# A change to a kernel

A Trainium2 kernel in Tile for eight cores. Each change is traced through the code before it is run; then its result is given, and at the end why.

## The reference

~~~python
import jax, jax.numpy as jnp
from jax import lax
import numpy as np
D_MODEL = 1024
BATCH = 1
SEQ = 512
DEPTH = 2
N_MIXERS = 2
CHUNK = 64
RMS_EPS = 1e-6
RWKV_HEAD = 64
RWKV_HEADS = D_MODEL // RWKV_HEAD
DECAY_LORA = max(32, int(round(1.8 * D_MODEL ** 0.5 / 32)) * 32)
A_LORA = max(32, int(round(1.8 * D_MODEL ** 0.5 / 32)) * 32)
GATE_LORA = max(32, int(round(0.6 * D_MODEL ** 0.8 / 32)) * 32)
GN_EPS = 64e-5
N_SHIFT_MIX = 6
SGU_BLOCK = 128
D_SGU = D_MODEL
SGU_GROUPS = 8
SGU_GROUP_DIM = D_SGU // SGU_GROUPS
LN_EPS = 1e-5
D_FF = -(-8 * D_MODEL // (3 * 256)) * 256
N_A = (DEPTH + 1) // N_MIXERS + (0 if N_MIXERS == 2 else 0)
N_B = DEPTH // N_MIXERS
kernel_name = "rwkv7_sgu_interleaved_sandwich_trunk"
def _rmsnorm(x, g):
    x32 = x.astype(jnp.float32)
    y = x32 * lax.rsqrt(jnp.mean(x32 * x32, axis=-1, keepdims=True) + RMS_EPS)
    return (y * g.astype(jnp.float32)).astype(x.dtype)
def _token_shift(x):
    return jnp.pad(x[:, :-1], ((0, 0), (1, 0), (0, 0)))
def _rwkv7_scan(r, w, k, v, a, b):
    B, T, H, N = r.shape
    def step(S, inp):
        r_t, w_t, k_t, v_t, a_t, b_t = inp
        sa = jnp.einsum('bhij,bhj->bhi', S, a_t)
        S = (S * w_t[:, :, None, :]
             + sa[..., None] * b_t[:, :, None, :]
             + v_t[..., None] * k_t[:, :, None, :])
        y = jnp.einsum('bhij,bhj->bhi', S, r_t)
        return S, y
    xs = tuple(jnp.moveaxis(t, 1, 0) for t in (r, w, k, v, a, b))
    S0 = jnp.zeros((B, H, N, N), jnp.float32)
    _, y = lax.scan(step, S0, xs)
    return jnp.moveaxis(y, 0, 1)
def _rwkv7_time_mix(x, mix, w_rkv, w0, w1, w2, a0, a1, a2, g1, g2,
                    k_k, k_a, r_k, gn_w, gn_b, w_o):
    B, T, D = x.shape
    H, N = RWKV_HEADS, RWKV_HEAD
    f32 = jnp.float32
    xx = _token_shift(x) - x
    xs = x[None] + xx[None] * mix[:, None, None, :]
    r, k, v = jnp.einsum('cbtd,cde->cbte', xs[:3], w_rkv)
    xw, xa, xg = xs[3], xs[4], xs[5]
    w_raw = (w0 + jnp.tanh(xw @ w1) @ w2).astype(f32)
    w_log = -jax.nn.softplus(-w_raw) - 0.5
    decay = jnp.exp(-jnp.exp(w_log))
    a = jax.nn.sigmoid(a0 + (xa @ a1) @ a2)
    g = jax.nn.sigmoid(xg @ g1) @ g2
    heads = lambda t: t.reshape(B, T, H, N).astype(f32)
    kk = heads(k * k_k)
    kk = kk / jnp.maximum(jnp.sqrt(jnp.sum(kk * kk, axis=-1, keepdims=True)), 1e-12)
    k = k * (1.0 + (a - 1.0) * k_a)
    r_h, k_h, v_h, a_h = heads(r), heads(k), heads(v), heads(a)
    y = _rwkv7_scan(r_h, decay.reshape(B, T, H, N), k_h, v_h, -kk, kk * a_h)
    mu = jnp.mean(y, axis=-1, keepdims=True)
    var = jnp.mean(jnp.square(y - mu), axis=-1, keepdims=True)
    y = (y - mu) * lax.rsqrt(var + GN_EPS)
    y = y * gn_w.reshape(H, N).astype(f32) + gn_b.reshape(H, N).astype(f32)
    y = y + jnp.sum(r_h * k_h * r_k.astype(f32), axis=-1, keepdims=True) * v_h
    y = y.reshape(B, T, D).astype(x.dtype)
    return (y * g) @ w_o
def _sgu_mixer(x, w_in, b_in, ln_w, ln_b, ws, bs, w_out):
    B, T, D = x.shape
    h = jax.nn.gelu(x @ w_in + b_in, approximate=False)
    u, v = jnp.split(h, 2, axis=-1)
    v32 = v.astype(jnp.float32)
    mu = jnp.mean(v32, axis=-1, keepdims=True)
    var = jnp.mean(jnp.square(v32 - mu), axis=-1, keepdims=True)
    v = ((v32 - mu) * lax.rsqrt(var + LN_EPS) * ln_w.astype(jnp.float32)
         + ln_b.astype(jnp.float32)).astype(x.dtype)
    n_blk = T // SGU_BLOCK
    vb = v.reshape(B, n_blk, SGU_BLOCK, SGU_GROUPS, SGU_GROUP_DIM)
    chunk_id = jnp.arange(SGU_BLOCK) // CHUNK
    mask = chunk_id[None, :] <= chunk_id[:, None]
    ws_m = jnp.where(mask[None], ws, jnp.zeros((), ws.dtype))
    s = jnp.einsum('gij,bnjgc->bnigc', ws_m, vb) + bs.T[None, None, :, :, None]
    s = s.reshape(B, T, D_SGU)
    return (u * s) @ w_out
def _swiglu(x, w_gate, w_up, w_down):
    return (jax.nn.silu(x @ w_gate) * (x @ w_up)) @ w_down
def setup_float32(seed: int = 0) -> dict:
    key = jax.random.key(0)
    ks = jax.random.split(key, 32)
    D = D_MODEL
    nrm = lambda k, shape, scale: jax.random.normal(k, shape, jnp.float32) * scale
    return {
        "x": nrm(ks[0], (BATCH, SEQ, D), 1.0),
        "norm_gains": 1.0 + nrm(ks[1], (DEPTH, 4, D), 0.1),
        "rwkv_mix": jax.random.uniform(ks[2], (N_A, N_SHIFT_MIX, D), jnp.float32),
        "rwkv_w_rkv": nrm(ks[3], (N_A, 3, D, D), D ** -0.5),
        "rwkv_w0": jax.random.uniform(ks[4], (N_A, D), jnp.float32, -6.5, -1.5),
        "rwkv_w1": nrm(ks[5], (N_A, D, DECAY_LORA), D ** -0.5),
        "rwkv_w2": nrm(ks[6], (N_A, DECAY_LORA, D), 0.5 * DECAY_LORA ** -0.5),
        "rwkv_a0": nrm(ks[7], (N_A, D), 0.1),
        "rwkv_a1": nrm(ks[8], (N_A, D, A_LORA), D ** -0.5),
        "rwkv_a2": nrm(ks[9], (N_A, A_LORA, D), 0.5 * A_LORA ** -0.5),
        "rwkv_g1": nrm(ks[10], (N_A, D, GATE_LORA), D ** -0.5),
        "rwkv_g2": nrm(ks[11], (N_A, GATE_LORA, D), GATE_LORA ** -0.5),
        "rwkv_k_k": 0.85 + nrm(ks[12], (N_A, D), 0.05),
        "rwkv_k_a": 1.0 + nrm(ks[13], (N_A, D), 0.05),
        "rwkv_r_k": -0.04 + nrm(ks[14], (N_A, RWKV_HEADS, RWKV_HEAD), 0.02),
        "rwkv_gn_w": 1.0 + nrm(ks[15], (N_A, D), 0.1),
        "rwkv_gn_b": nrm(ks[16], (N_A, D), 0.02),
        "rwkv_w_o": nrm(ks[17], (N_A, D, D), D ** -0.5),
        "sgu_w_in": nrm(ks[18], (N_B, D, 2 * D_SGU), D ** -0.5),
        "sgu_b_in": nrm(ks[19], (N_B, 2 * D_SGU), 0.02),
        "sgu_ln_w": 1.0 + nrm(ks[20], (N_B, D_SGU), 0.1),
        "sgu_ln_b": nrm(ks[21], (N_B, D_SGU), 0.02),
        "sgu_ws": nrm(ks[22], (N_B, SGU_GROUPS, SGU_BLOCK, SGU_BLOCK), SGU_BLOCK ** -0.5),
        "sgu_bs": 1.0 + nrm(ks[23], (N_B, SGU_GROUPS, SGU_BLOCK), 0.1),
        "sgu_w_out": nrm(ks[24], (N_B, D_SGU, D), D_SGU ** -0.5),
        "ffn_w_gate": nrm(ks[25], (DEPTH, D, D_FF), D ** -0.5),
        "ffn_w_up": nrm(ks[26], (DEPTH, D, D_FF), D ** -0.5),
        "ffn_w_down": nrm(ks[27], (DEPTH, D_FF, D), D_FF ** -0.5),
    }
def reference_float32(x, norm_gains,
              rwkv_mix, rwkv_w_rkv, rwkv_w0, rwkv_w1, rwkv_w2, rwkv_a0, rwkv_a1, rwkv_a2,
              rwkv_g1, rwkv_g2, rwkv_k_k, rwkv_k_a, rwkv_r_k, rwkv_gn_w, rwkv_gn_b, rwkv_w_o,
              sgu_w_in, sgu_b_in, sgu_ln_w, sgu_ln_b, sgu_ws, sgu_bs, sgu_w_out,
              ffn_w_gate, ffn_w_up, ffn_w_down):
    for i in range(DEPTH):
        j = i // N_MIXERS
        h = _rmsnorm(x, norm_gains[i, 0])
        if i % N_MIXERS == 0:
            h = _rwkv7_time_mix(h, rwkv_mix[j], rwkv_w_rkv[j], rwkv_w0[j], rwkv_w1[j],
                                rwkv_w2[j], rwkv_a0[j], rwkv_a1[j], rwkv_a2[j], rwkv_g1[j],
                                rwkv_g2[j], rwkv_k_k[j], rwkv_k_a[j], rwkv_r_k[j],
                                rwkv_gn_w[j], rwkv_gn_b[j], rwkv_w_o[j])
        else:
            h = _sgu_mixer(h, sgu_w_in[j], sgu_b_in[j], sgu_ln_w[j], sgu_ln_b[j],
                           sgu_ws[j], sgu_bs[j], sgu_w_out[j])
        x = x + _rmsnorm(h, norm_gains[i, 1])
        h = _rmsnorm(x, norm_gains[i, 2])
        h = _swiglu(h, ffn_w_gate[i], ffn_w_up[i], ffn_w_down[i])
        x = x + _rmsnorm(h, norm_gains[i, 3])
    return x
_drawn_inputs = setup_float32
def setup_float32(seed=0):
    import zlib
    import numpy as np
    out = dict(_drawn_inputs(seed))
    spreads = {}
    factors = {'rwkv_w1': 3.001,
     'rwkv_w2': 2.974,
     'rwkv_gn_b': 2.967,
     'sgu_b_in': 4.129,
     'sgu_ln_b': 7.808}
    for name, (base, spread) in spreads.items():
        noise = np.random.default_rng([zlib.crc32(name.encode()), seed]).standard_normal(out[name].shape)
        drawn = base * np.exp(spread * noise) if base else spread * noise
        out[name] = __import__('jax').numpy.asarray(drawn.astype(out[name].dtype))
    for name, factor in factors.items():
        out[name] = (out[name] * factor).astype(out[name].dtype)
    return out
def setup_inputs():
    return {k: jnp.asarray(v).astype(jnp.bfloat16) for k, v in setup_float32(0).items()}
def reference(**inputs):
    out = reference_float32(**{k: v.astype(jnp.float32) for k, v in inputs.items()})
    return jax.tree.map(lambda v: v.astype(jnp.bfloat16), out)
~~~

## The kernel

This version passes the check below. Parts that the changes do not touch are left out, as marked.

~~~python
import math
import ml_dtypes
import numpy as np
from concourse import mybir
import concourse.bass as bass
F32 = mybir.dt.float32
BF = mybir.dt.bfloat16
AF = mybir.ActivationFunctionType
OP = mybir.AluOpType
ALL = ("core_a", "core_b", "hbm")
GROUPS = [list(range(8))]
def input_shard_spec():
    return {
# ... lines 14 to 25 left out
        "sgu_ln_w": (None, ALL),
# ... lines 27 to 33 left out
def kernel(tc, ins, outs):
    nc = tc.nc
    out = outs[0]
    V, S, PE, PL, SP = nc.vector, nc.scalar, nc.tensor, nc.gpsimd, nc.sync
    LAM = math.exp(-0.5)
    from contextlib import ExitStack
    with tc.sbuf_pool(name="sb", bufs=1) as pool, tc.psum_pool(name="ps", bufs=8) as pp, ExitStack() as es:
# ... lines 41 to 43 left out
        def sb(shape, dt=BF, name=None, tag=None):
            cnt[0] += 1
            name = name or f"t{cnt[0]}"
            return cur[0].tile(shape, dt, name=name, tag=tag or name)
        def keep(shape, dt=BF, name=None):
            return pool.tile(shape, dt, name=name)
        def ps(shape=(128, 512), dt=F32):
            cnt[0] += 1
            return pp.tile(list(shape), dt, name=f"ps{cnt[0]}", tag="ps")
        LNE, EXT, SIL, GEL = "natural_log_exp_and_others", "exp_and_others", "silu_and_others", "gelu_and_others"
        SETOF = {AF.Ln: (LNE,), AF.Exp: (LNE, EXT), AF.Tanh: (EXT,), AF.Silu: (SIL,), AF.Gelu: (GEL,)}
        tstate = {"set": None, "last": None, "pre": None}
        def nosync(a, b, why):
            tc.add_manual_dep(a.ins, b.ins.name, mybir.DependencyInfo(mybir.DependencyClass.NoSync, mybir.DependencyReason.DATA), reason=why)
        def table(name):
            p_ = S.preload_act_table_set(name)
            for q_ in tstate["last"] or []:
                nosync(p_, q_, "table order")
            tstate.update(set=name, last=[p_], pre=p_)
        def act(o, i, f, **kw):
            if f in SETOF and tstate["set"] not in SETOF[f]:
                table(SETOF[f][0])
            r_ = S.activation(o, i, f, **kw)
            if f in SETOF:
                nosync(r_, tstate["pre"], "table set")
                tstate["last"].append(r_)
            return r_
        sched = {mybir.EngineType.PE, mybir.EngineType.Activation, mybir.EngineType.DVE, mybir.EngineType.Pool}
        with tc.manual_schedule(engines=sched):
            ones = keep([128, 128], name="ones")
            V.memset(ones[:], 1.0)
            ident = keep([128, 128], name="ident")
            PL.affine_select(ident[:], ones[:], pattern=[[1, 128]], compare_op=OP.is_equal, fill=0.0, base=0, channel_multiplier=-1)
# ... lines 77 to 79 left out
            SP.dma_start(x_sb[:], ins["x"][0])
            rows = sb([14, 1024], name="rows")
            S.dma_start(rows[0:8, :], ins["norm_gains"].rearrange("i n d -> (i n) d"))
            SP.dma_start(rows[8:14, :], ins["rwkv_mix"][0])
# ... lines 84 to 86 left out
            S.dma_start(wl1[:], ins["rwkv_w1"][0].rearrange("(p k) e -> p k e", p=128))
            table(LNE)
            SP.dma_start(al1[:], ins["rwkv_a1"][0].rearrange("(p k) e -> p k e", p=128))
            SP.dma_start(gl1[:], ins["rwkv_g1"][0].rearrange("(p k) e -> p k e", p=128))
            wr = sb([128, 24, 128], name="wr")
            def load_wr(c):
                SP.dma_start(wr[:, c * 8:c * 8 + 8, :], ins["rwkv_w_rkv"][0, c].rearrange("(p k) e -> p k e", p=128))
# ... lines 94 to 96 left out
            for i, n in enumerate(["rwkv_w0", "rwkv_a0", "rwkv_k_k", "rwkv_k_a"]):
                SP.dma_start(vrow[i:i + 1, 0, :], ins[n][:, :])
            lvm = sb([128, 12, 64], name="lvm")
            wa2 = sb([128, 128], name="wa2")
            eps6 = keep([128, 1], F32, name="eps6")
# ... lines 102 to 115 left out
            zer = keep([128, 128], name="zer")
# ... lines 117 to 122 left out
            V.scalar_tensor_tensor(cen[:], blk[:], -1.0 / 64, ident[:], OP.mult, OP.add)
# ... lines 124 to 128 left out
            epsl = keep([128, 1], F32, name="epsl")
            V.memset(epsl[:], 1e-5)
# ... lines 131 to 143 left out
            SP.dma_start(lvm[:].rearrange("p a b -> p (a b)"), tabd[:])
            load_wr(0)
            SP.dma_start(wa2[0:64, :], ins["rwkv_w2"][0])
            SP.dma_start(wa2[64:128, :], ins["rwkv_a2"][0])
            id64 = lvm[:, 9, :]
            pid_s = SP.partition_id()
            g2 = sb([128, 2, 128], name="g2")
            def warm(n):
                pz_ = ps()
                for _ in range(n):
                    PE.matmul(pz_[:], lhsT=ones[:], rhs=wz[:], start=True, stop=True)
            warm(3)
# ... lines 156 to 161 left out
            def rstd_of(sq):
                pm = ps([128, 64])
                for k in range(8):
                    PE.matmul(pm[:], lhsT=ones[:], rhs=sq[:, k * 64:(k + 1) * 64], start=(k == 0), stop=(k == 7))
                ln = sb([128, 64], F32)
                act(ln[:], pm[:], AF.Ln, bias=eps6[:], scale=1.0 / 1024)
                rs = sb([128, 64], F32)
                act(rs[:], ln[:], AF.Exp, scale=-0.5)
                return rs[:].unsqueeze(1).to_broadcast([128, 8, 64])
            def prenorm(xT, i, n):
                sq = square_of(xT[:])
                xg = sb([128, 8, 64], F32)
                V.tensor_tensor(xg[:], v3(xT[:]), gain(i, n), OP.mult)
# ... lines 175 to 178 left out
            def postnorm(z, xT, i, n):
# ... lines 180 to 186 left out
                V.tensor_tensor(xn[:], t[:].rearrange("p k t -> p (k t)"), xT[:], OP.add)
                return xn
            def gather(dst, dst_all, src, pat):
                with tc.collective(replica_groups=GROUPS, shared_outs=[dst_all], sems=1) as cc:
                    (recv,) = cc.sems
                    inc = cc.remote_dma_broadcast_einops(dst, src, remote_sem=recv, repeat=pat)
                    cc.wait_inc(recv, inc, acquire=[dst_all])
# ... lines 194 to 198 left out
            px = [ps([128, 4, 64], BF) for _ in range(2)]
# ... lines 200 to 204 left out
            cols = keep([128, 8, 14], F32, name="cols")
            V.tensor_copy(cols[:], pc[:])
            def gain(i, n):
                return cols[:, :, i * 4 + n].unsqueeze(2).to_broadcast([128, 8, 64])
            def colb(m, n):
                return cols[:, :, 8 + m].unsqueeze(2).to_broadcast([128, 8, n])
# ... lines 211 to 231 left out
            table(EXT)
            for f in HF:
                V.tensor_tensor(dh[:, f, 0:65], hp[:, f, 0:65], hp[:, f, 1:66], OP.subtract)
            xT = keep([128, 512], F32, name="xT0")
# ... lines 236 to 241 left out
            def xs_of(eng, m):
                eng.tensor_tensor(xs[m][:], dh[:, :, 0:65], mixB[m][:, :, 0:65], OP.mult)
                eng.tensor_tensor(xs[m][:], xs[m][:], hp[:, :, 1:66], OP.add)
# ... lines 245 to 247 left out
            for f in range(2):
                V.tensor_tensor(xs1[f][:], xs1[f][:], hp[:, HF[f], 1:66], OP.add)
            V.tensor_tensor(dg5[:], dh[:, :, 0:65], mixB[5][:, :, 0:65], OP.mult)
            pl = [ps([128, 65]) for _ in range(3)]
# ... lines 252 to 257 left out
            vc = keep([128, 2, 16], F32, name="vc")
# ... lines 259 to 262 left out
            pk = [ps([128, 256]) for _ in range(2)]
# ... lines 264 to 268 left out
            with tc.collective(replica_groups=GROUPS, shared_outs=[xa1[0][:], xa1[1][:], lg[:], xa[0][:], lq[:], xa[2][:]], sems=6) as cc:
# ... lines 270 to 273 left out
                for f in range(2):
                    send(xa1[f][:], xs1[f][:], f, "R p k t -> S p k R t")
                V.tensor_tensor(xs[2][:], dh[:, :, 0:65], mixB[2][:, :, 0:65], OP.mult)
                V.tensor_tensor(xs[2][:], xs[2][:], hp[:, :, 1:66], OP.add)
                act(lh[:], pl[0][:], AF.Copy)
                send(lg[:], lh[:], 2, "R p t -> S p R t")
                PL.dma_start(wr[:, 16:24, :], ins["rwkv_w_rkv"][0, 2].rearrange("(p k) e -> p k e", p=128))
                SP.dma_start(g2[:, 0, :], ins["rwkv_g2"][0, 0:128, :])
                SP.dma_start(g2[0:32, 1, :], ins["rwkv_g2"][0, 128:160, :])
                for i, n in enumerate(["rwkv_gn_w", "rwkv_gn_b", "sgu_ln_w", "sgu_ln_b"]):
                    SP.dma_start(vrow[i:i + 1, 1, :], ins[n][:, :])
                SP.dma_start(vrow[4:5, 1, :], ins["rwkv_r_k"].rearrange("o h n -> o (h n)"))
                burow = keep([1, 128], name="burow")
                SP.dma_start(burow[:], ins["sgu_b_in"][:, bass.ds(pid_s * 128, 128)])
                act(vc[:, 0], vp[:], AF.Copy)
                act(lp[0:32, 1, :], pl[2][0:32, :], AF.Copy)
                gate_lora(1, 128, 0)
                act(lp[:, 0, :], pl[1][:], AF.Copy)
                send(xa[0][:], xs[0][:], 3, "R p k t -> S p k R t")
                send(lq[:], lp[:], 4, "R p c t -> S p c R t")
                send(xa[2][:], xs[2][:], 5, "R p k t -> S p k R t")
                for s_, inc, dst in pend:
                    cc.wait_inc(s_, inc, acquire=[dst])
            V.tensor_tensor(xa1[0][:, :, 1:8, 0], xa1[0][:, :, 1:8, 0], xa1[0][:, :, 0:7, 64], OP.add)
            for f in range(2):
                V.tensor_copy(v3(xT[:])[:, 4 * f:4 * f + 4], px[f][:])
            w0, a0, k_k, k_a = [vc[:, 0, i:i + 1] for i in range(4)]
            gn_w, gn_b, ln_w, ln_b, r_k = [vc[:, 1, i:i + 1] for i in range(5)]
# ... lines 302 to 310 left out
            V.tensor_scalar(oka[:], k_a, -0.5, 1.0, OP.mult, OP.add)
            V.tensor_tensor(xa1[1][:, :, 1:8, 0], xa1[1][:, :, 1:8, 0], xa1[1][:, :, 0:7, 64], OP.add)
            def m3(m):
                return m.unsqueeze(1).to_broadcast([128, 4, 64])
            HR = [slice(0, 64), slice(64, 128)]
            G2 = range(2)
            def fix(eng, t):
                eng.tensor_tensor(t[:, :, 1:8, 0], t[:, :, 1:8, 0], t[:, :, 0:7, 64], OP.add)
# ... lines 319 to 326 left out
            kkr, ksq, rnx, prn = ([None] * 2 for _ in range(4))
            en, kk, aen, ka, kb, kp, Kt, rt, pr, pv, vt = ([None] * 2 for _ in range(11))
            BI = [sb([128, 4, 2, 64], name=f"BI{g}") for g in G2]
            Bt = [BI[g][:, :, 0, :] for g in G2]
            for g in G2:
                PL.tensor_copy(BI[g][:, :, 1, :], id64.unsqueeze(1).to_broadcast([128, 4, 64]))
# ... lines 333 to 337 left out
            def pairs(dst, lhs, rhs, start=True):
                for c in range(4):
                    for r in HR:
                        PE.matmul(dst[r, c, :], lhsT=lhs(r, c), rhs=rhs(r, c), start=start, stop=True, skip_group_check=not start)
            for f, g in ((0, 0), (0, 1), (1, 0)):
                k_proj(f, g)
            V.tensor_tensor(lg[:, 1:8, 0], lg[:, 1:8, 0], lg[:, 0:7, 64], OP.add)
# ... lines 345 to 352 left out
            def th_w(g):
                act(sg[g][:], pwa[0][:, g * 256:g * 256 + 256], AF.Tanh, bias=w0h[:], scale=0.5)
            def th_a(g):
                act(ag[g][:], pwa[1][:, g * 256:g * 256 + 256], AF.Tanh, bias=a0h[:], scale=0.5)
            def kb_of(g):
                kb[g] = sb([128, 256])
                act(kb[g][:], pk[g][:], AF.Copy)
# ... lines 360 to 372 left out
            def spread(g):
                rnx[g] = sb([128, 2, 2, 64])
                V.tensor_copy(rnx[g][:], r4[g][:].unsqueeze(3).to_broadcast([128, 2, 2, 64]))
# ... lines 376 to 379 left out
            def decay_a(g):
                V.tensor_scalar(sg[g][:], sg[g][:], 1.0, None, OP.add)
            def decay_b(g):
                V.tensor_tensor_scan(cs[g][:], cmask[:], sg[g][:], 0.0, OP.mult, OP.add)
            X, XT, LT, pX, pXT, pLT, pL, pz, Z = ([None] * 2 for _ in range(9))
# ... lines 385 to 393 left out
            def exps(g):
                en[g] = sb([128, 256])
                act(en[g][:], cs[g][:], AF.Exp, scale=LAM / 2)
                act(ep[g][:, :, 1:65], v3(cs[g][:]), AF.Exp, scale=-LAM / 2)
# ... lines 398 to 400 left out
            def ab(g):
                aen[g] = sb([128, 256])
                V.scalar_tensor_tensor(aen[g][:], ag[g][:], 1.0, en[g][:], OP.add, OP.mult)
                V.tensor_tensor(Bt[g], v3(kk[g][:]), v3(aen[g][:]), OP.mult)
                V.tensor_tensor(At[g], v3(kk[g][:]), ep[g][:, :, 0:64], OP.mult)
            def kcopy(g):
                ka[g] = sb([128, 256])
                act(ka[g][:], ag[g][:], AF.Identity, scale=hka[:], bias=oka[:])
# ... lines 409 to 419 left out
            def init(g, mid=None):
# ... lines 421 to 428 left out
                V.tensor_tensor(X[g], X[g], m3(id64), OP.add)
            def zero(t):
                PE.matmul(t[:], lhsT=zer[:], rhs=cmask[:], start=True, stop=True, skip_group_check=True)
            def full(dst, lhs, rhs, start=False):
                PE.matmul(dst[:], lhsT=lhs, rhs=rhs, start=start, stop=True, skip_group_check=True)
# ... lines 434 to 436 left out
            def load_xt(g):
                full(pXT[g], ident[:], XT[g])
                XT[g] = sb([128, 4, 64], name=f"XTi_{g}")[:]
                act(XT[g], pXT[g][:], AF.Copy)
# ... lines 441 to 446 left out
            def z_mask(g, li):
                Z[g] = sb([128, 4, 64], name=f"Z{li}_{g}")
                V.tensor_tensor(Z[g][:], pz[g][:], m3(lvm[:, li, :]), OP.mult)
            def x_up(g, li):
                pairs(pX[g], lambda r, c: XT[g][r, c, :], lambda r, c: Z[g][r, c, :], start=False)
                X[g] = sb([128, 4, 64], name=f"X{li}_{g}")[:]
                act(X[g], pX[g][:], AF.Copy)
            def xt_up(g, li):
                XTo = XT[g]
                pairs(pXT[g], lambda r, c: Z[g][r, c, :], lambda r, c: XTo[r, c, :], start=False)
                XT[g] = sb([128, 4, 64], name=f"XT{li}_{g}")[:]
                act(XT[g], pXT[g][:], AF.Copy)
# ... lines 459 to 463 left out
            def evac(dst, lhs, rhs, mask=None, scale=None, defer=True):
                pt = ps([128, 4, 64])
                pairs(pt, lhs, rhs)
                if scale is not None:
                    act(dst, pt[:], AF.Copy, scale=scale)
# ... lines 469 to 479 left out
            def f_dg(g):
                PL.tensor_tensor(dg[g], ep[g][:, :, 64:65].to_broadcast([128, 4, 64]), m3(id64), OP.mult)
# ... lines 482 to 485 left out
            def f_vb(g):
# ... lines 487 to 489 left out
                act(f2(vt[g][:]), pv[g][:], AF.Copy)
# ... lines 491 to 496 left out
            def f_ra(g):
                act(RA[g], pL[g][:, :, 1, :], AF.Copy, scale=-1.0)
            def f_mq(g):
                pt = wide(Kt[g], ARD[g][:, :, 0:2])
                late.append(lambda: V.tensor_tensor(MQ[g][:], pt[:], lvm[:, 7:9, :].unsqueeze(1).to_broadcast([128, 4, 2, 64]), OP.mult))
            def f_pb(g):
                pt = wide(Bt[g], ARD[g][:, :, 1:3])
                act(BD[g], pt[:, :, 1, :], AF.Copy, scale=0.5)
# ... lines 505 to 507 left out
            def f_kd(g):
                evac(KD[g][:], lambda r, c: Kt[g][r, c, :], lambda r, c: dg[g][r, c, :], scale=1.0)
            def f_ru(g):
                evac(RU[g], lambda r, c: MT[g][r, c, :], lambda r, c: VV[g][r, c, :], scale=1.0)
# ... lines 512 to 515 left out
            def f_gg():
                act(gg[:], pg[0][:], AF.Copy, scale=0.5)
# ... lines 518 to 521 left out
            def gb_of(g):
                o = slice(g * 256, g * 256 + 256)
                late.append(lambda: V.tensor_tensor(gb[:, o], pb[g][:], f2(vt[g][:]), OP.mult))
                late.append(lambda: PL.tensor_scalar(gb[:, o], gb[:, o], gn_b, None, OP.add))
# ... lines 526 to 528 left out
            def late_cols(g):
                vp = ps([128, 16], BF)
                PE.transpose(vp[:], vrow[:, 1, :], ident[0:16, 0:16])
                act(vc[:, 1], vp[:], AF.Copy)
            def v_of(g, f):
# ... lines 534 to 536 left out
                if f == 1:
                    vt[g] = sb([128, 4, 64])
                    act(f2(vt[g][:]), pv[g][:], AF.Copy)
            ob = ones[:, 0:64].unsqueeze(1).to_broadcast([128, 8, 64])
# ... lines 541 to 565 left out
            pr = [ps([128, 256]) for _ in range(2)]
# ... lines 567 to 583 left out
            act(rt[0][:], pr[0][:], AF.Copy)
            act(gh[:, 0], lq[:, 0, :, 0:64], AF.Tanh, scale=0.5)
            act(gh[0:32, 1], lq[0:32, 1, :, 0:64], AF.Tanh, scale=0.5)
# ... lines 587 to 591 left out
            act(rt[1][:], pr[1][:], AF.Copy)
# ... lines 593 to 610 left out
            acc = dict(start=False, skip_group_check=True)
            def s_local(g):
                n = 4 - g
                pS[g] = ps([128, n, 64])
                PE.matmul(pS[g][:], lhsT=zer[:], rhs=cmask[:, 0:64 * n], start=True, stop=True, skip_group_check=True)
# ... lines 616 to 618 left out
            def half(g, li, fs, zm=True):
# ... lines 620 to 625 left out
                for f, *q in fs:
# ... lines 627 to 656 left out
            def wu(g):
                for f in range(2):
# ... lines 659 to 664 left out
                    else:
                        act(WU[g][:, 2:4], pt[:], AF.Copy)
# ... lines 667 to 673 left out
            def pg_add(g, f):
                fs = slice(2 * f, 2 * f + 2)
                V.tensor_tensor(PG[g][:, fs], pPG[g][:, fs], ARD[g][:, fs, 1:3], OP.add)
# ... lines 677 to 681 left out
            def y_zero(q):
                n = YG[q][1]
                pY[q] = ps([128, n, 64])
                PE.matmul(pY[q][:], lhsT=zer[:], rhs=wz[:, 0:64 * n], start=True, stop=True, skip_group_check=True)
# ... lines 686 to 699 left out
            ysq, pvar, lnv = [None] * 2, [None] * 2, [None] * 2
# ... lines 701 to 712 left out
            def norm_ln(q):
                n = YG[q][1]
                lnv[q] = sb([128, n * 64], F32)
                act(lnv[q][:], pvar[q][:], AF.Ln, bias=epsg[:], scale=1.0 / 64)
            def norm_ex(q):
                n = YG[q][1]
                rsv[q] = sb([128, n * 64])
                act(rsv[q][:], lnv[q][:], AF.Exp, scale=-0.5)
            def norm_b(q):
# ... lines 722 to 724 left out
                V.tensor_tensor(y4[:, o], yt[q][:], gb[:, o], OP.add)
# ... lines 726 to 733 left out
            table(LNE)
            bdu(0)
            st_copy(0)
            pg_mm(0)
            pg_add(0, 0)
            flush()
            s_local(1)
            y_zero(0)
            y_zero(1)
            s_step(0)
            st_copy(1)
            pg_add(0, 1)
            bdu(1)
            pg_mm(1)
            y_local(0)
            s_step(1)
            st_copy(2)
            pg_add(1, 0)
            y_local(1)
            y_local(2)
            s_step(2)
            st_copy(3)
            pg_add(1, 1)
            gb_mm(1)
            gb_of(1)
            y_local(3)
            y_step(0)
            s_step(3)
            st_copy(4)
            flush()
            gb_gate(0)
            gb_gate(1)
            y_local(4)
            y_local(5)
            y_step(1)
            y_step(2)
            s_step(4)
            st_copy(5)
            y_step(3)
            norm_sq(0, 0)
            y_local(6)
            y_step(4)
            s_step(5)
            norm_sq(0, 1)
            norm_ln(0)
            y_local(7)
            st_copy(6)
            y_step(5)
            y_step(6)
            norm_sq(1, 0)
            norm_y(0)
            norm_ex(0)
            norm_sq(1, 1)
            norm_y(1)
            norm_ln(1)
            norm_ex(1)
            norm_b(0)
            norm_b(1)
            yg = keep([128, 8, 64], name="yg")
            a2a(yg[:], y4[:], "R p (S t) -> S p R t")
        wo = keep([128, 8, 1024], name="wo")
        wov = ins["rwkv_w_o"][0].rearrange("(k p) e -> p k e", p=128)
        wout = keep([128, 8, 1024], name="wout")
        woutv = ins["sgu_w_out"][0].rearrange("(k p) e -> p k e", p=128)
        wgt, wup, wdn = [keep([128, 8, 352], name="wg0")], [keep([128, 8, 352], name="wu0")], [keep([128, 3, 1024], name="wd0")]
        wiu = keep([128, 8, 128], name="wiu")
        wiv = keep([128, 8, 128], name="wiv")
        bv = keep([1, 128], name="bv")
# ... lines 802 to 807 stand in the diff
                for q in range(2):
                    SP.dma_start(wt[i][:, 4 * q:4 * q + 4, :], src[:, 4 * q:4 * q + 4, :])
            d = ins["ffn_w_down"][i]
            SP.dma_start(wdn[i][:, 0:2, :], d[0:256, :].rearrange("(k p) e -> p k e", p=128))
            SP.dma_start(wdn[i][0:96, 2, :], d[256:352, :])
        with tc.manual_schedule(engines={mybir.EngineType.SP}):
            PL.tensor_copy(wo[0:1, 0, 0:1], lg[0:1, 0, 0:1])
            for q in range(4):
                SP.dma_start(wo[:, 2 * q:2 * q + 2, :], wov[:, 2 * q:2 * q + 2, :])
            load_ffn(0)
# ... lines 818 to 823 stand in the diff
            SP.dma_start(wiv[:], wiw[:, :, bass.ds(pid_s * 128 + 1024, 128)])
            for q in range(4):
                SP.dma_start(wout[:, 2 * q:2 * q + 2, :], woutv[:, 2 * q:2 * q + 2, :])
        phase.close()
        cur[0] = es.enter_context(tc.sbuf_pool(name="phB", bufs=1, reuse_waits="tile"))
        wgt.append(sb([128, 8, 352], name="wg1"))
        wup.append(sb([128, 8, 352], name="wu1"))
        wdn.append(sb([128, 3, 1024], name="wd1"))
        wz2 = sb([128, 512], name="wz2")
        def warm(n):
            p_ = ps()
            for _ in range(n):
                PE.matmul(p_[:], lhsT=ones[:], rhs=wz2[:], start=True, stop=True)
        def bc(ap, n=4):
            return ap.unsqueeze(1).to_broadcast([128, n, 64])
        def halves(t):
            return [t[:, 0:4], t[:, 4:8]]
        def prep(xT, i, n, i2, n2):
            gg = sb([128, 8], F32, tag="gg")
            V.tensor_tensor(gg[:], cols[:, :, i * 4 + n], cols[:, :, i2 * 4 + n2], OP.mult)
            gq = sb([128, 8], F32, tag="gq")
            V.tensor_tensor(gq[:], cols[:, :, i * 4 + n], cols[:, :, i * 4 + n], OP.mult)
            G2 = sb([128, 8, 128], tag="G2")
            PL.tensor_copy(G2[:], gq[:].unsqueeze(2).to_broadcast([128, 8, 128]))
            sqx = sb([128, 512], tag="sqx")
            act(sqx[:], xT[:], AF.Square)
            xgp = sb([128, 8, 64], F32, tag="xgp")
            V.tensor_tensor(xgp[:], v3(xT[:]), gain(i, n), OP.mult)
            xg2 = sb([128, 8, 64], F32, tag="xg2")
            V.tensor_tensor(xg2[:], v3(xT[:]), gain(i2, n2), OP.mult)
            sx = sb([128, 64], F32, tag="sx")
            return gg, G2, xgp, xg2, sx, sqx
        def prep_sum(P):
            pm = ps([128, 64])
            for k in range(8):
                PE.matmul(pm[:], lhsT=ones[:], rhs=P[5][:, k * 64:(k + 1) * 64], start=(k == 0), stop=(k == 7))
            V.tensor_copy(P[4][:], pm[:])
        def rsqrt_of(s, square=False):
            ln = sb([128, 64], F32)
            act(ln[:], s[:], AF.Ln, bias=eps6[:], scale=1.0 / 1024)
            rs = sb([128, 64], F32)
            act(rs[:], ln[:], AF.Exp, scale=-0.5)
            if not square:
                return rs
            rq = sb([128, 64], F32)
            act(rq[:], ln[:], AF.Exp, scale=-1.0)
            return rs, rq
        KP = ((0, 2), (2, 2), (4, 4))
        def residual_h(z, P):
            gg, G2, xgp, xg2, sx, _ = P
            sq, zx, zq = sb([128, 8, 64], tag="sq"), sb([128, 8, 64], tag="zx"), sb([128, 8, 64], F32, tag="zq")
            pa, pb, pc_ = ps([128, 64]), ps([128, 64]), ps([128, 64])
            for f in range(2):
                act(halves(sq)[f], z[f][:], AF.Square)
                V.tensor_tensor(halves(zx)[f], z[f][:], halves(xgp)[f], OP.mult)
                V.tensor_tensor(halves(zq)[f], z[f][:], gg[:, 4 * f:4 * f + 4].unsqueeze(2).to_broadcast([128, 4, 64]), OP.mult)
            for f in range(2):
                for k in range(4 * f, 4 * f + 4):
                    PE.matmul(pa[:], lhsT=ones[:], rhs=sq[:, k, :], start=(k == 0), stop=(k == 7))
            for f in range(2):
                for k in range(4 * f, 4 * f + 4):
                    PE.matmul(pb[:], lhsT=G2[:, k, :], rhs=sq[:, k, :], start=(k == 0), stop=(k == 7))
                for k in range(4 * f, 4 * f + 4):
                    PE.matmul(pc_[:], lhsT=ones[:], rhs=zx[:, k, :], start=(k == 0), stop=(k == 7))
            rs, rq = rsqrt_of(pa, square=True)
# ... lines 889 to 891 left out
            V.tensor_tensor(s1[:], s1[:], sx[:], OP.add)
            V.tensor_tensor(s2[:], s1[:], s2[:], OP.add)
            V.tensor_scalar(s2[:], s2[:], 0.0, None, OP.max)
            rs2 = rsqrt_of(s2)
            for f, eng in ((1, PL), (0, V)):
                eng.tensor_tensor(halves(zq)[f], halves(zq)[f], bc(rs[:]), OP.mult)
                eng.tensor_tensor(halves(zq)[f], halves(zq)[f], halves(xg2)[f], OP.add)
            h = [sb([128, nk, 64], tag=f"h{q}") for q, (_, nk) in enumerate(KP)]
            for q, (k0, nk) in enumerate(KP):
                V.tensor_tensor(h[q][:], zq[:, k0:k0 + nk, :], bc(rs2[:], nk), OP.mult)
            return h, rs
        def residual_x(z, rs, xT, i, n):
# ... lines 904 to 908 left out
            PL.tensor_tensor(xn[:], t[:].rearrange("p k t -> p (k t)"), xT[:], OP.add)
            return xn
        def gather2(h, nm):
            hx = [sb([128, nk, 512], name=f"{nm}{q}", tag=f"{nm[:2]}{q}") for q, (_, nk) in enumerate(KP)]
            with tc.collective(replica_groups=GROUPS, shared_outs=[t[:] for t in hx], sems=len(KP)) as cc:
                inc = [cc.remote_dma_broadcast_einops(hx[q][:], h[q][:], remote_sem=cc.sems[q], repeat="R p k t -> S p k (R t)")
                       for q in range(len(KP))]
                for q in range(len(KP)):
                    cc.wait_inc(cc.sems[q], inc[q], acquire=[hx[q][:]])
            return [hx[q][:, k, :] for q, (_, nk) in enumerate(KP) for k in range(nk)]
        def out_proj(w, src):
            z = [ps([128, 4, 64]) for _ in range(2)]
# ... lines 921 to 925 left out
        def ffn_up(i, hx, P=None, hook=None):
            acts = []
            pgu = {}
            def mm(m, j, ks):
                o, n = MT_[m]
                for k in ks:
                    PE.matmul(pgu[m, j][0:n, :], lhsT=(wgt, wup)[j][i][:, k, o:o + n], rhs=hx[k], start=(k == 0), stop=(k == 7))
# ... lines 933 to 944 left out
            for k0, nk in KP[:-1]:
                for m in range(2):
                    for j in range(2):
                        mm(m, j, range(k0, k0 + nk))
            k0, nk = KP[-1]
            for m in range(2):
                for j in range(2):
                    mm(m, j, range(k0, k0 + nk))
                if m == 0 and P is not None:
                    prep_sum(P)
                glu(m)
            for j in range(2):
                pgu[2, j] = ps()
                mm(2, j, range(8))
            glu(2)
            return acts
        PIECES = ((0, 4), (4, 2), (6, 2))
        def ffn_down(i, acts):
            part = [sb([128, nd, 512], name=f"part{i}_{q}", tag=f"part{q}") for q, (_, nd) in enumerate(PIECES)]
            rec = [sb([128, 8, nd, 64], name=f"rec{i}_{q}", tag=f"rec{q}") for q, (_, nd) in enumerate(PIECES)]
            table(LNE)
            with tc.collective(replica_groups=GROUPS, shared_outs=[t[:] for t in rec], sems=3) as cc:
                pd = {}
                def mm(d, ms):
                    for m in ms:
                        ac, n = acts[m]
                        PE.matmul(pd[d][:], lhsT=wdn[i][0:n, m, d::8], rhs=ac[0:n, :], start=(m == 0), stop=(m == 2))
                inc = []
                for d in (0, 1):
                    pd[d] = ps()
                    mm(d, (0, 1))
                for q, (d0, nd) in enumerate(PIECES):
                    for d in range(d0, d0 + nd):
                        if d < 2:
                            mm(d, (2,))
                        else:
                            pd[d] = ps()
                            mm(d, (0, 1, 2))
                        if d % 2 == 0 or d == 1:
                            V.tensor_copy(part[q][:, d - d0, :], pd[d][:])
                        else:
                            act(part[q][:, d - d0, :], pd[d][:], AF.Copy)
                    inc.append(cc.remote_dma_broadcast_einops(rec[q][:], part[q][:], remote_sem=cc.sems[q], rearrange="R p d (S t) -> S p R d t"))
                for q in range(3):
                    cc.wait_inc(cc.sems[q], inc[q], acquire=[rec[q][:]])
            z = [ps([128, 4, 64]) for _ in range(2)]
            for q, (d0, nd) in enumerate(PIECES):
                for r in range(8):
                    PE.matmul(z[d0 // 4][:, d0 % 4:d0 % 4 + nd, :], lhsT=ident[:], rhs=rec[q][:, r], start=(r == 0), stop=(r == 7))
            return z
        with tc.manual_schedule(engines=sched):
            V.memset(wz2[:], 0.0)
            P = prep(xT, 0, 1, 0, 2)
            prep_sum(P)
            warm(2)
            z = out_proj(wo, yg)
            h, rs = residual_h(z, P)
            table(SIL)
            hx = gather2(h, "hf0")
            xT = residual_x(z, rs, xT, 0, 1)
            for t in (wgt[1], wup[1]):
                for q in (0, 4):
                    PL.tensor_copy(t[0:1, q, 0:1], h[0][0:1, 0, 0:1])
            for q in (0, 2):
                PL.tensor_copy(wdn[1][0:1, q, 0:1], h[0][0:1, 0, 0:1])
            load_ffn(1)
            warm(13)
            P = prep(xT, 0, 3, 1, 0)
# ... lines 1013 to 1019 stand in the diff
                    PE.transpose(p[:], burow[:], ident[0:1, 0:1])
                    V.tensor_copy(bu[:], p[:])
                    p = ps([128, 128], BF)
                    PE.transpose(p[:], ws_sb[:], ident[:])
                    V.tensor_copy(wsT[:], p[:])
                    V.memset(wsT[64:128, 0:64], 0.0)
                elif m == 1:
                    p = ps([1, 128])
                    PE.matmul(p[:], lhsT=ones[:, 0:1], rhs=wsT[:], start=True, stop=True)
# ... lines 1029 to 1037 stand in the diff
            table(GEL)
# ... lines 1039 to 1090 stand in the diff
            h, rs = residual_h(z, P)
            table(SIL)
            hx = gather2(h, "hf1")
            xT = residual_x(z, rs, xT, 1, 1)
            warm(13)
            acts = ffn_up(1, hx)
            z = ffn_down(1, acts)
            sq, zg = sb([128, 8, 64], tag="sq"), sb([128, 8, 64], F32, tag="zq")
            pa = ps([128, 64])
            for f in range(2):
                act(halves(sq)[f], z[f][:], AF.Square)
                V.tensor_tensor(halves(zg)[f], z[f][:], gain(1, 3)[:, 4 * f:4 * f + 4], OP.mult)
                for k in range(4 * f, 4 * f + 4):
                    PE.matmul(pa[:], lhsT=ones[:], rhs=sq[:, k, :], start=(k == 0), stop=(k == 7))
            rs = rsqrt_of(pa)
            xb = sb([128, 8, 64], name="xb")
            xv = v3(xT[:])
            for f, eng in ((1, PL), (0, V)):
                eng.tensor_tensor(halves(zg)[f], halves(zg)[f], bc(rs[:]), OP.mult)
                eng.tensor_tensor(halves(xb)[f], halves(zg)[f], xv[:, 4 * f:4 * f + 4], OP.add)
            po = [ps([64, 4, 128], BF) for _ in range(2)]
            for k in range(8):
                PE.transpose(po[k // 4][:, k % 4, :], xb[:, k, :], ident[:])
            xo = [sb([64, 512], name=f"xo{q}") for q in range(2)]
            for q in range(2):
                xov = xo[q][:].rearrange("t (p k) -> t k p", k=8)
                V.tensor_copy(xov[:, 0:4], po[0][:, :, q * 64:q * 64 + 64])
                act(xov[:, 4:8], po[1][:, :, q * 64:q * 64 + 64], AF.Copy)
            og = [sb([64, 8, 512], name=f"og{q}") for q in range(2)]
            with tc.collective(replica_groups=GROUPS, shared_outs=[t[:] for t in og], sems=2) as cc:
                inc = [cc.remote_dma_broadcast_einops(og[q][:], xo[q][:], remote_sem=cc.sems[q], repeat="R p f -> S p R f") for q in range(2)]
                for q in range(2):
                    cc.wait_inc(cc.sems[q], inc[q], acquire=[og[q][:]])
            ov = out[0].rearrange("(r t) d -> t r d", t=64)
            SP.dma_start(ov[:, :, 0:512], og[0][:])
            S.dma_start(ov[:, :, 512:1024], og[1][:])
~~~

## The check

Each version is built for the chip and then run in the instruction-level simulator with its race detector on. The run must end, and the outputs must be finite and agree with the reference within bounds. A version can fail by a data race, a semaphore race, a deadlock, NaN or inf, wrong values, a read of memory that it has not written, or a refusal by the build. The simulator fills memory that was never written with NaN and refuses most reads of bytes that still belong to an earlier tile. Tile gives a tile its slot at its first write; tiles of one tag take their slots in the order in which the code first writes them, while other ready work may be reordered; a deadlock over slots is found when the kernel is built. The race detector takes semaphore waits and drains, with what follows from them, as order. Queue order serves between TensorE's matmuls and transposes, except in the row-tile case below; on another engine it does not order a compute instruction's write after an earlier compute instruction's read, whatever the distance. It also counts as data races, when nothing orders them, two engines on one PSUM bank and 32-partition quadrant, reads included; two matmuls from different row tiles of one tiling mode into one bank and quadrant; and two Pool instructions in which different Q7 cores both read or both write the same 16 partitions, the cores being counted from each operand's start partition. A wait on an engine's compute instruction covers its earlier compute instructions. Most reads of SBUF or PSUM bytes last written under another tensor's name are refused, padding included.

## Change 1, to the kernel above

~~~diff
--- before.py
+++ after.py
@@ -802,6 +802,7 @@
         ws_sb = keep([128, 128], name="ws_sb")
         bs_sb = keep([1, 128], name="bs_sb")
         lbrow = keep([1, 128], name="lbrow")
+        lwrow = keep([1, 128], name="lwrow")
         def load_ffn(i):
             for wt, nm in ((wgt, "ffn_w_gate"), (wup, "ffn_w_up")):
                 src = ins[nm][i].rearrange("(p k) e -> p k e", p=128)
@@ -818,6 +819,7 @@
             SP.dma_start(ws_sb[:], ins["sgu_ws"][0, 0])
             SP.dma_start(bs_sb[:], ins["sgu_bs"][0])
             SP.dma_start(lbrow[:], ins["sgu_ln_b"][:, :])
+            SP.dma_start(lwrow[:], ins["sgu_ln_w"][:, :])
             SP.dma_start(bv[:], ins["sgu_b_in"][:, bass.ds(pid_s * 128 + 1024, 128)])
             wiw = ins["sgu_w_in"][0].rearrange("(p k) e -> p k e", p=128)
             SP.dma_start(wiu[:], wiw[:, :, bass.ds(pid_s * 128, 128)])
@@ -1013,7 +1015,7 @@
             bu = sb([128, 1], F32, name="bu")
             wsT = sb([128, 128], name="wsT")
             rsrow = sb([1, 128], name="rsrow")
-            T2 = sb([128, 128], F32, name="T2")
+            LW = sb([128, 128], F32, name="LW")
             def sgu_consts(m):
                 if m == 0:
                     p = ps([128, 1], BF)
@@ -1029,9 +1031,8 @@
                     V.tensor_copy(rsrow[:], p[:])
                 else:
                     p = ps([128, 128])
-                    PE.matmul(p[:], lhsT=lbrow[:], rhs=rsrow[:], start=True, stop=False)
-                    PE.matmul(p[:], lhsT=ones[0:1, :], rhs=bs_sb[:], start=False, stop=True)
-                    V.tensor_copy(T2[:], p[:])
+                    PE.matmul(p[:], lhsT=ones[0:1, :], rhs=lwrow[:], start=True, stop=True)
+                    V.tensor_copy(LW[:], p[:])
             acts = ffn_up(0, hx, P, sgu_consts)
             z = ffn_down(0, acts)
             h, rs = residual_h(z, P)
@@ -1039,52 +1040,64 @@
             hx = gather2(h, "hs")
             xT = residual_x(z, rs, xT, 0, 3)
             warm(9)
-            P = prep(xT, 1, 1, 1, 2)
             vg = sb([128, 4, 128], F32, name="vg")
             st = sb([128, 2, 4], F32, name="st")
             pu_ = ps()
             pvt = [ps([128, 128]) for _ in range(4)]
             for t in range(4):
                 PE.matmul(pvt[t][:], lhsT=ones[0:1, :], rhs=bv[:], start=True, stop=False)
-            for k0, nk in KP:
+            def umm(k0, nk):
                 for k in range(k0, k0 + nk):
                     PE.matmul(pu_[:], lhsT=wiu[:, k, :], rhs=hx[k], start=(k == 0), stop=(k == 7))
+            def vmm(t, k0, nk):
+                for k in range(k0, k0 + nk):
+                    PE.matmul(pvt[t][:], lhsT=hx[k][:, t * 128:(t + 1) * 128], rhs=wiv[:, k, :], start=False, stop=(k == 7))
+            for k0, nk in KP[:-1]:
+                umm(k0, nk)
                 for t in range(4):
-                    for k in range(k0, k0 + nk):
-                        PE.matmul(pvt[t][:], lhsT=hx[k][:, t * 128:(t + 1) * 128], rhs=wiv[:, k, :], start=False, stop=(k == 7))
-            prep_sum(P)
+                    vmm(t, k0, nk)
+            for t in range(4):
+                vmm(t, *KP[-1])
+                act(vg[:, t, :], pvt[t][:], AF.Gelu, accum_out=st[:, 0, t:t + 1])
+                jk = sb([128, 128], F32, name=f"jk{t}")
+                V.scalar_tensor_tensor(jk[:], vg[:, t, :], 1.0, vg[:, t, :], OP.mult, OP.mult, accum_out=st[:, 1, t:t + 1])
+            umm(*KP[-1])
+            stg = sb([128, 8, 8], F32, name="stg")
+            gather(stg[:], stg[:], st[:].rearrange("p a t -> p (a t)"), "R p e -> S p R e")
             ug = sb([128, 512], name="ug")
             act(ug[:], pu_[:], AF.Gelu, bias=bu[:])
+            table(LNE)
+            P = prep(xT, 1, 1, 1, 2)
+            prep_sum(P)
+            psg = [ps([128, 2, 128]) for _ in range(2)]
             for t in range(4):
-                act(vg[:, t, :], pvt[t][:], AF.Gelu, accum_out=st[:, 0, t:t + 1])
-                jk = sb([128, 128], F32, tag="jk")
-                V.scalar_tensor_tensor(jk[:], vg[:, t, :], 1.0, vg[:, t, :], OP.mult, OP.mult, accum_out=st[:, 1, t:t + 1])
-            table(LNE)
-            stg = sb([128, 8, 8], F32, name="stg")
-            gather(stg[:], stg[:], st[:].rearrange("p a t -> p (a t)"), "R p e -> S p R e")
+                PE.matmul(psg[t // 2][:, t % 2, :], lhsT=lbrow[:], rhs=rsrow[:], start=True, stop=False, skip_group_check=True)
+                PE.matmul(psg[t // 2][:, t % 2, :], lhsT=ones[0:1, :], rhs=bs_sb[:], start=False, stop=False, skip_group_check=True)
             sm = sb([128, 8], F32)
             V.tensor_reduce(sm[:], stg[:].rearrange("p r e -> p e r"), mybir.AxisListType.X, OP.add)
-            V.tensor_scalar(sm[:], sm[:], 1.0 / 1024, None, OP.mult)
-            mu = sm[:, 0:4]
-            var = sb([128, 4], F32)
-            V.tensor_tensor(var[:], mu, mu, OP.mult)
-            V.tensor_tensor(var[:], sm[:, 4:8], var[:], OP.subtract)
+            var, m2, mu = sb([128, 4], F32), sb([128, 4], F32), sb([128, 4], F32)
+            V.scalar_tensor_tensor(m2[:], sm[:, 0:4], -1.0 / 1024, sm[:, 0:4], OP.mult, OP.mult)
+            V.tensor_scalar(mu[:], sm[:, 0:4], 1.0 / 1024, None, OP.mult)
+            V.tensor_tensor(var[:], sm[:, 4:8], m2[:], OP.add)
             V.tensor_scalar(var[:], var[:], 0.0, None, OP.max)
-            act(var[:], var[:], AF.Ln, bias=epsl[:])
-            rsl = sb([128, 4], F32)
-            act(rsl[:], var[:], AF.Exp, scale=-0.5)
-            vn = sb([128, 4, 128], name="vn")
-            psg = [ps([128, 2, 128]) for _ in range(2)]
-            sgt = sb([128, 4, 128], F32, name="sgt")
+            lnv, rsl = sb([128, 4], F32), sb([128, 4], F32)
+            act(lnv[:], var[:], AF.Ln, bias=epsl[:], scale=1.0 / 1024)
+            act(rsl[:], lnv[:], AF.Exp, scale=-0.5)
+            vn = [sb([128, 128], name=f"vn{t}") for t in range(4)]
+            wst = [sb([128, 128], name=f"wst{t}") for t in range(4)]
             us = sb([128, 4, 128], name="us")
             for t in range(4):
-                V.tensor_scalar(vn[:, t, :], vg[:, t, :], sm[:, t:t + 1], rsl[:, t:t + 1], OP.subtract, OP.mult)
-                PE.matmul(psg[t // 2][:, t % 2, :], lhsT=vn[:, t, :], rhs=wsT[:], start=True, stop=True)
+                V.scalar_tensor_tensor(vn[t][:], vg[:, t, :], mu[:, t:t + 1], LW[:], OP.subtract, OP.mult)
+            for t in range(4):
+                if t < 2:
+                    act(wst[t][:], wsT[:], AF.Copy, scale=rsl[:, t:t + 1])
+                else:
+                    V.tensor_scalar(wst[t][:], wsT[:], rsl[:, t:t + 1], None, OP.mult)
+            for t in range(4):
+                PE.matmul(psg[t // 2][:, t % 2, :], lhsT=vn[t][:], rhs=wst[t][:], start=False, stop=True, skip_group_check=True)
             for f in range(2):
                 fs = slice(2 * f, 2 * f + 2)
-                V.scalar_tensor_tensor(sgt[:, fs], psg[f][:], ln_w, T2[:].unsqueeze(1).to_broadcast([128, 2, 128]), OP.mult, OP.add)
-                V.tensor_tensor(us[:, fs], sgt[:, fs], ug[:].rearrange("p (a b) -> p a b", b=128)[:, fs], OP.mult)
-            warm(5)
+                V.tensor_tensor(us[:, fs], psg[f][:], ug[:].rearrange("p (a b) -> p a b", b=128)[:, fs], OP.mult)
             ug2 = sb([128, 8, 64], name="ug2")
             a2a(ug2[:], us[:].rearrange("p a b -> p (a b)"), "R p (S t) -> S p R t")
             z = out_proj(wout, ug2)
~~~

### Trace

1. The diff, hunk by hunk.
   - Hunk 1: new `lwrow`, a [1,128] bf16 tile from `keep`.
   - Hunk 2: SP loads it from `sgu_ln_w`.
   - Hunk 3: `T2` becomes `LW`, same shape and dtype.
   - Hunk 4: the third branch of `sgu_consts` now does one K=1 matmul, ones × `lwrow`, copied to `LW`.
   - Hunk 5a: `prep`, `prep_sum` and `table(LNE)` move later. The u and v matmuls are reordered, the Gelu of v and `jk{t}` run per t, and the gather is issued before the Gelu of u.
   - Hunk 5b: both `psg` banks are opened early by bias matmuls. The statistics are rescaled, `vn[t]` and `wst[t]` become separate tiles, and the final matmuls use `start=False`. `sgt` and `warm(5)` go.

2. `lwrow`: is it written, under that name, before its read? `SP.dma_start(lwrow[:], ins["sgu_ln_w"][:, :])` writes it, and the only reader is `rhs=lwrow[:]` in `sgu_consts`, far later. The spec line `"sgu_ln_w": (None, ALL)` divides 1024 by 8, giving 128 columns, which matches. A DMA to one SBUF partition is legal, and Tile adds the wait for the tracked read. Closed.

3. `LW`: `ones[0:1, :]` is [1,128] and `lwrow` is [1,128], so the result is `p[m,c] = lnw[c]` for all 128 partitions m. In `vn[t]` the partition is the token and the free index is the channel, so `LW[token, c]` is the weight needed. `V.tensor_copy(LW[:], p[:])` writes the whole tile before use. `T2` has no remaining reader in the printed code. Closed.

4. v matmuls. Each `pvt[t]` has its own PSUM tile, and two live tiles never share a bank. The bias matmul starts with `start=True`. k = 0,1 and 2,3 run in the first two KP pieces for each t; k = 4..7 run in `vmm(t, *KP[-1])`, with stop at k=7. `pu_` gets `start` at k=0 through `umm(0, 2)`, and k=4..7 come last through `umm(*KP[-1])`. Each accumulator sees every k once. ACT reads `pvt[0]` while PE writes `pvt[1]`, a different bank. Closed.

5. PSUM slots, eight under one tag. The live tiles are `pvt` (4), `pu_` (1), then `pm` of `prep_sum` (1), then `psg` (2): eight at most even if nothing were yet freed. `z` of `out_proj` needs two more, and by then the readers of `pvt` precede the `st` gather and have finished. Could a cycle arise through `prep_sum(P)` in the PE queue? It needs `sqx`, made on ACT after `act(ug...)`, which needs `umm`, earlier on PE. DVE then copies `pm` before `tensor_reduce`. No cycle is seen.

6. Activation tables. The order on ACT is the Gelu of v four times, the Gelu of u, `table(LNE)`, Square, Ln, Exp. Does `residual_h` need another set? Its Ln and Exp are in LNE, and `tstate` is already LNE. Closed.

7. Statistics. `st[:,0,t]` is written by ACT's `accum_out` and `st[:,1,t]` by DVE's. The eight columns are gathered to `stg[128, 8, 8]` and summed over r. With S the sum and Q the sum of squares, `m2 = -S*S/1024` and `var = Q - S²/1024`, clamped at 0. Ln has `scale=1.0 / 1024` and bias `epsl`, so it sees var/1024 + 1e-5. That is the reference variance plus epsilon. `mu = S/1024`. Closed.

8. Scaling. `vn = (vg - mu) * LW` carries token j on partitions, and `wst = wsT * rsl[j]` has j on partitions too. The product sum over j of vn[j,c]·rsl[j]·ws[i,j] equals the normalised, weighted v through the masked mix. For t<2 the scaling is `act(..., AF.Copy, scale=rsl[:, t:t + 1])`, a per-partition pointer scale. The Trainium skill's ScalarE page states that scale may be a [128,1] pointer operand. The printed passing code uses a pointer scale only with `AF.Identity`; whether the builder takes one on Copy is not shown, and nothing printed refuses it.

9. `psg`. `ps([128, 2, 128])` in F32 is 256 columns, 1024 bytes per partition, within one 2 KiB bank. So `psg[0][:, 0, :]` and `psg[0][:, 1, :]` share one bank and all four quadrants. Question: does opening the second half disturb the first? The first loop by hand:
   - t=0: `lhsT=lbrow[:], rhs=rsrow[:], start=True` clears the bank's bits, writes columns 0–127 and sets their bits. The `bs_sb` matmul with `start=False` adds. Columns 0–127 now hold ln_b[c]·rowsum[i] + bs[i], bits set.
   - t=1: the same pair on columns 128–255. Its `start=True` clears the bits of the whole 2 KiB bank over the written quadrants, as the Trainium skill's PSUM page states, and keeps the data. The bits of columns 128–255 are then set; those of columns 0–127 stay clear.
   - t=2 and t=3 do the same in `psg[1]`: columns 0–127 end with clear bits.

10. The later matmul by hand: `PE.matmul(psg[t // 2][:, t % 2, :], lhsT=vn[t][:], rhs=wst[t][:], start=False, stop=True, skip_group_check=True)`.
   - t=0: `start=False` on columns with clear bits overwrites. The stored ln_b·rowsum + bs is lost.
   - t=1: bits set, so it adds. Correct.
   - t=2: overwrites, bias lost.
   - t=3: adds. Correct.

   Does any instruction between set the bits again? Only matmuls can change them, and those between on PE in the printed code write other banks: the `psg` tiles are live throughout, so no other tile takes their bank. PE completes matmuls in program order, so the t=1 clear always precedes the t=0 accumulation. `skip_group_check=True` only silences the group check. The suspicion stands.

11. Size of the error. `bs` is drawn as 1.0 + 0.1·normal, and `sgu_ln_b` is scaled up by 7.808, about 0.16 times the row sum. For token blocks 0 and 2 (256 of 512 tokens) s lacks about 1.0 in every channel, while the mixed part is itself of order 1. `V.tensor_tensor(us[:, fs], psg[f][:], ug..., OP.mult)` passes this into `out_proj`. The rmsnorm that follows rescales but cannot restore the missing u·bs component. The values stay finite: everything read was written.

12. Remaining places. `us` takes one PSUM input (`psg`) and one SBUF input (`ug`), legal for VectorE. The bias matmuls have K=1 and the last ones K=128, both starting at row 0, so no differing start row arises. `jk0`..`jk3` add 1.5 KiB per partition and `sgt` frees 2 KiB; growth is small. Deleting `warm(5)` removes no wait that a consumer needs. `stg` is read by `tensor_reduce` after `cc.wait_inc(recv, inc, acquire=[dst_all])`. Closed.

13. Weighing. No race, deadlock or unwritten read is found. The pointer scale on Copy is the only small doubt about the build. The bit clearing in step 9 is certain on every schedule: half of the SGU tokens lose their bias term, with no error raised. The forecast is finite but wrong output.

Verdict before the run: it gives wrong values (chance of passing: 4 in 100).

### Result

The version gave wrong values.

~~~text
AssertionError: relative error 3.302961e-01 > 2e-2
assert 0.3302960654983367 < 0.02
~~~

## Trying a fix

Step 9 names this fault: the error 0.3302960654983367 against 2e-2 fits the bias lost for t=0 and t=2 in step 10. Only the first matmul into each `psg` bank may carry `start=True`; the odd t then finds clear bits and overwrites.

~~~diff
--- before.py
+++ after.py
@@ -1072,5 +1072,5 @@
             psg = [ps([128, 2, 128]) for _ in range(2)]
             for t in range(4):
-                PE.matmul(psg[t // 2][:, t % 2, :], lhsT=lbrow[:], rhs=rsrow[:], start=True, stop=False, skip_group_check=True)
+                PE.matmul(psg[t // 2][:, t % 2, :], lhsT=lbrow[:], rhs=rsrow[:], start=(t % 2 == 0), stop=False, skip_group_check=True)
                 PE.matmul(psg[t // 2][:, t % 2, :], lhsT=ones[0:1, :], rhs=bs_sb[:], start=False, stop=False, skip_group_check=True)
             sm = sb([128, 8], F32)
~~~

Each bank is cleared once, at t=0 and t=2, before anything is kept in it. The odd halves start on clear bits, so their first matmul overwrites, and every later matmul adds. No tile, byte or instruction is added, and PE keeps program order. The remaining risk is a second numerical slip behind the first, in the bf16 `wst` or the rescaled statistics; both were recounted and look right. Chance of passing: 93 in 100.

The patched version passed the check.

The run confirms the patch on the simulator (the patched version was not run on a chip). It cures the fault: each bank's bits are cleared once, before either half holds a value, and all four bias terms reach the last matmuls. It gives up no overlap and no part of the change. The bf16 `wst` and the rescaled statistics, the risk that the forecast named, stay within the bound.

## Why change 1 failed

The deciding rule is the zero region on the Trainium skill's PSUM page: a matmul with `start=True` clears the written-bits of the whole 2 KiB bank over the quadrants it writes and keeps the data. Before the change each half of `psg` was one matmul with `start=True, stop=True`, and nothing was added to it later, so cleared bits did no harm. A chip would be harmed too: the page gives this clearing as measured on trn2, with wrong numbers and no error (this kernel on a chip: not run).

The trace in hindsight. The forecast of the trace was right. Steps 9 and 10 decided it, and step 11's counts hold: two of four blocks, 256 of 512 tokens.

Step 5 holds where it says that the readers of `pvt` have finished before `z` of `out_proj`: the `vn[t]` matmuls stand before `out_proj` on PE, and `vn[t]` is made from `vg[:, t, :]`, which ACT's Gelu writes as it reads `pvt[t]`.

Step 8's doubt about a pointer `scale` on `AF.Copy` is settled for build and simulator: the failing version ran, and the patched version keeps that line and passed. No second fault showed.

To carry over. When several accumulation groups in one PSUM bank and the same 32-partition quadrant are opened first and added to later, check whether a later group's `start=True` clears the bits of an earlier one that still awaits a `start=False` matmul. If it does, keep the groups on disjoint columns and give `start=True` only to the first matmul in that bank and quadrant, or open them with one matmul over all their columns. Groups in different quadrants of a bank do not disturb each other, and neither does a `start=True` that comes when the earlier group needs no further matmul.
